# A change to a kernel

A Trainium2 kernel in raw Bass. Each change is traced through the code before it is run; then its result is given, and at the end why.

## The inputs

From the reference program:

~~~python
D_MODEL = 1024
BATCH = 1
SEQ = 256
DEPTH = 2
DEC_BATCH = 8
DEC_SEQ = 4
PAST_LEN = 1024
PAGE_SIZE = 128
HEAD_DIM = 64
ROT_DIM = HEAD_DIM // 4
ROPE_THETA = 500000.0
NORM_EPS = 1e-6
SCALE = HEAD_DIM ** -0.5
NEG_INF = -1e30
TINY = 1e-30
FORCE = 1e9
DIL_PATTERNS = ((128, 1), (512, 4), (2048, 16))
N_DIL = len(DIL_PATTERNS)
A_HEADS = 8
A_KV = 2
A_REP = A_HEADS // A_KV
A_WIDTH = A_HEADS * HEAD_DIM
A_QBLOCK = 128
B_WIDTH = D_MODEL // 2
CONV_W = 3
C_HEADS = 8
C_KV = 2
C_REP = C_HEADS // C_KV
C_WIDTH = C_HEADS * HEAD_DIM
CMP_LEN = 32
CMP_STRIDE = 16
CMP_HIDDEN = 2 * HEAD_DIM
SLC_BLOCK = 64
SLC_TOP = 16
WIN_C = 512
BAND = 128
C_QBLOCK = 64
N_NSA_ROWS = 4
N_BRANCH = 3
IN_NAMES = tuple(n for n, _ in IN_SPLITS)
IN_OFFSETS = tuple(int(v) for v in np.cumsum([w for _, w in IN_SPLITS])[:-1])
N_IN = sum(w for _, w in IN_SPLITS)
kernel_name = 'hybrid_dilated_conv_nsa_decoder_step'
~~~

The reference program's inputs, by name, type and shape:

~~~text
x_prompt: float32 [1, 256, 1024]
x_sample: float32 [8, 4, 1024]
cache_dil1_kv: float32 [2, 8, 128, 2, 2, 64]
cache_dil4_kv: float32 [2, 8, 512, 2, 2, 64]
cache_dil16_kv: float32 [2, 8, 1024, 2, 2, 64]
cache_win_kv: float32 [2, 8, 512, 2, 2, 64]
state_conv: float32 [2, 8, 2, 512]
cache_nsa_kv: float32 [2, 80, 128, 4, 2, 64]
page_table: int32 [8, 8]
norm_g: float32 [2, 1024]
w_in: float32 [2, 1024, 9752]
conv_w: float32 [2, 3, 512]
cmp_pe_k: float32 [2, 32, 64]
cmp_pe_v: float32 [2, 32, 64]
cmp_wk1: float32 [2, 2048, 128]
cmp_wk2: float32 [2, 128, 64]
cmp_wv1: float32 [2, 2048, 128]
cmp_wv2: float32 [2, 128, 64]
w_up_a: float32 [2, 512, 1024]
w_up_b: float32 [2, 512, 1024]
w_up_c: float32 [2, 512, 1024]
w_out: float32 [2, 1024, 1024]
final_norm_g: float32 [1024]
~~~

## The kernel

This version passes the check below. Parts that the changes do not touch are left out, as marked.

~~~python
import concourse.bass as bass
from concourse import mybir
import collections
import itertools
import numpy as np
FP32 = mybir.dt.float32
BF16 = mybir.dt.bfloat16
I32 = mybir.dt.int32
R32 = mybir.dt.float32r
ALU = mybir.AluOpType
ACT = mybir.ActivationFunctionType
AX = mybir.AxisListType
P = 128
D_MODEL = 1024
KT = D_MODEL // P
DEPTH = 2
SEQ = 256
REQ = 8
NEW = 4
NS = REQ * NEW
T = SEQ + NS
PROMPT_STORES = 3
POOL_PAGES = 15
POOL_PAGES_FIRST = 8
NEW_STORES = 6
PAST = 1024
PAGE = 128
PAGES = PAST // PAGE
HD = 64
HALF_ROT = 8
THETA = 500000.0
KV = 2
REP = 4
HEADS = KV * REP
EPS = 1e-6
NEG = -1e30
SCALE = HD ** -0.5
WIDTH = 512
WT = WIDTH // P
CMP_LEN, CMP_STRIDE, SLC = 32, 16, 64
NCP = (SEQ - CMP_LEN) // CMP_STRIDE + 1
NROW = (SEQ // 2 + 16) // 8
POS_ROW = SEQ // 2 // 8
NCS = (PAST - CMP_LEN) // CMP_STRIDE + 1
NBLK = PAST // SLC
NPH = (REQ * PAGES * 5) // 4
D1, D4, D16, WIN = 128, 512, 1024, 512
K16 = D16 // 16 * NEW
HB = 2
RB = REQ // HB
PARTS = (P, P, NS)
TOK0 = (0, P, 2 * P)
G_TOK = 7
KEYED = ("d1", "d4", "d16", "win", "slc")
NK = len(KEYED)
VW = NK * P
VCOL = {n: P * i for i, n in enumerate(KEYED)}
A_TYPES = ("d1", "d4", "d16")
STEP = 4
CLASS = SEQ // STEP
A_KEYS = SEQ + 2 * CLASS
TOGETHER = (("A", 0), ("A", 1), ("C", 0))
FILLS_BANK = (("C", 1, REP - 1),)
TILES = [("k", t) for t in KEYED] + [("cmp", 0), ("cmp", 1)] + [("q", t, r) for t in range(4) for r in range(REP)] + \
        [("v", t) for t in KEYED]
V_SLC = TILES.index(("v", "slc"))
V_FIRST, K_SLC = TILES.index(("v", "d1")), TILES.index(("k", "slc"))
RAW_AFTER = {("q", 2, 0): ("k", 0, 1), ("q", 3, 0): ("q", 0, 1), ("v", "d1"): ("q", 1, 1), ("v", "slc"): ("k", 1, 0)}
ROPE_AT = {4: ("k", 0, 0), 5: ("k", 1, 0), 7: ("k", 0, 1)} | {9 + 4 * t + 2 * h: ("q", t, h) for t in range(4) for h in range(2)}
ROPE_LATER = {{4: 6, 5: 7, 7: 8}.get(i, i): z for i, z in ROPE_AT.items()}
SPLIT_AHEAD = 3
WARM_UP = 9
NORM_AT = {10 + 2 * i: i for i in range(KT)}
MIX = P + K16 + 3 * NS
S_MIX, S_WIN = D4, D4 + MIX
S_WNEW = S_WIN + WIN
S_SNEW = S_WNEW + NS
S_SLC = S_SNEW + NS
S_CMP = S_SLC + PAST
S_ALL = S_CMP + 64
MASK_COLS = dict(a=2 * A_KEYS, c=256, cmp0=256, cmp1=256, sd4=D4, smix0=MIX, smix1=MIX, swin=WIN,
                 smisc0=P, smisc1=P)
def mask_at():
    at, out = 0, {}
    for name, n in MASK_COLS.items():
        out[name] = (at, at + n)
        at += n
    return out, at
class Now:
    layer = 0
def of_layer(key, layer):
    return (Now.layer if layer is None else layer, key)
class Signal:
    def __init__(self, nc, name, keys, by=1):
        self.sem, self.by, self.name = nc.alloc_semaphore(name), by, name
        self.place = {k: i + 1 for i, k in enumerate(keys)}
        assert len(self.place) == len(keys), name
        self.raised = 0
    def inc(self, key, layer=None):
        self.raised += 1
        assert self.place[of_layer(key, layer)] == self.raised, (self.name, key)
        return self.sem, self.by
    def at(self, key, layer=None):
        return self.sem, self.by * self.place[of_layer(key, layer)]
class Ring:
    def __init__(self, nc, name, keys, n, by=1, parts=lambda key: 1, free=True, first=0, given=(), restart=False,
# ... lines 107 to 109 left out
        self.full = [nc.alloc_semaphore(f"{name}{b}_full") for b in range(n)]
        self.free = [nc.alloc_semaphore(f"{name}{b}_free") for b in range(n)] if free else None
        self.released = set()
        self.slot, self.nth, self.fills, self.last = {}, {}, {}, {}
# ... lines 114 to 122 left out
    def buf(self, key, layer=None):
        return self.slot[of_layer(key, layer)]
    def fill(self, key, layer=None):
        return self.full[self.buf(key, layer)], self.by
    def is_full(self, key, layer=None):
        return self.full[self.buf(key, layer)], self.by * self.fills[of_layer(key, layer)]
    def release(self, key):
        k = of_layer(key, None)
        assert k not in self.released, k
        self.released.add(k)
        return self.free[self.slot[k]], 1
    def is_free(self, key):
        return self.free[self.buf(key)], self.nth[of_layer(key, None)] - 1
    def is_used(self, key, layer=None):
        return self.free[self.buf(key, layer)], self.nth[of_layer(key, layer)]
    def before(self, key):
        return self.last[of_layer(key, None)]
def wait(eng, sem_value):
    if sem_value[1] > 0:
        eng.wait_ge(*sem_value)
def by_class(z):
    lead = " ".join("pqr"[0:len(z.shape) - 1])
    return z.rearrange(f"{lead} (m c) -> {lead} c m", c=STEP)
def prompt_units():
    return [(br, qt, r) for br in "AC" for qt in range(2) for r in range(REP)]
FEATS = [("za", kt) for kt in range(WT)] + [("zc", kt) for kt in range(WT)] + \
        [(kind, kt) for kt in range(WT) for kind in ("h", "c", "b", "zb")]
def unit_types(u):
    return ("slc", "win") if u[0] == "C" else A_TYPES
def unit_chunks(u):
    if u[0] == "A":
        return [("d1", 0), ("d1", 1), ("d4 and d16", u[1])]
    return [(t, kb) for t in unit_types(u) for kb in range(u[1] + 1)]
def unit_turns(u):
    pieces = [(i, g) for i in range(len(unit_chunks(u))) for g in range(KV)]
    return [pieces[j:j + 4] for j in range(0, len(pieces), 4)]
def turns_in(u):
    return range(len(unit_turns(u)))
def steps(layer):
    out = []
    def splits(item, *quarters):
        return [(kind, item, q) for q in quarters for kind in ("round", "split")]
    def of_tile(kind, n):
        return (kind, ("tok", n // 4) if n < len(TILES) else ("feat", 0), n % 4)
    def tile_splits(*places):
        return [of_tile(kind, n) for n in places for kind in ("round", "split")]
# ... lines 169 to 193 left out
    def next_feat():
        n = len(FEATS) - len(feats)
        return [("feat",) + feats.pop(0)] + ([("pages", 0)] if n == 20 else [("pages", 1), ("pages", 2)] if n == 23 else [])
    coming = {kind: iter(range(SPLIT_AHEAD, len(FEATS))) for kind in ("round", "split")}
    def ahead(kind):
        return [(kind, ("feat", n // 4), n % 4) for n in itertools.islice(coming[kind], 1)]
# ... lines 200 to 222 left out
    def piece(*between):
        z = next(done)
        ends = z[3] and z[0:3] != (1, 1, 1)
        hpost, htail, ahead = [("hpost",) + z[0:3]] * ends, [("htail",) + z[0:3]] * ends, begin()
        if z[0:3] in ((0, 1, 1), (1, 0, 1)):
            return [("hid",) + z, *between] + hpost + ahead[0:1] + htail + ahead[1:]
        return [("hid",) + z, *between] + hpost + ahead + htail
# ... lines 230 to 276 left out
def start(layer, i):
    return [(layer, ("start", i))] + [(layer, ("square", i))] * (layer > 0)
def program_steps():
    halves = lambda layer, q: [(layer, (kind, ("tok", 0), q)) for kind in ("round", "split")]
    out = []
    for c in range(KT):
        out += start(0, c) + [(0, ("square", z)) for z in {2: (0, 1)}.get(c, ())] + [(0, ("first", c))]
        out += [(0, ("square", c - 2))] * (c >= 4)
    for layer in range(DEPTH):
        out += steps(layer)
        for i in range(KT):
            early = {i: [(layer, (kind, ("down", 1), i - 1)) for kind in ("round", "split")] for i in range(1, 5)}
            if layer + 1 < DEPTH:
                early |= {5: halves(layer + 1, 0), 6: halves(layer + 1, 1), 7: [(layer + 1, ("round", ("tok", 0), 2))]}
            out += early.get(i, [])[0:1] + [(layer, ("down", i // 4, i % 4))]
            out += start(layer + 1, i)[::-1 if layer + 1 == DEPTH else 1] + early.get(i, [])[1:2]
    return out + [(DEPTH, ("root",)), (DEPTH, ("spread",))] + [(DEPTH, ("y", i)) for i in range(KT // 2)]
def trunk_program(nc, a, o):
    ALL = program_steps()
    STEPS = [s for layer, s in ALL if layer == 0]
    LAYERS = range(DEPTH)
    UNITS = prompt_units()
    MASK, NMASK = mask_at()
    SBUF_BASE = -(-nc.sbuf_base // 32) * 32
    of = lambda *kinds: [s for s in STEPS if s[0] in kinds]
    all_of = lambda *kinds: [(layer, s) for layer, s in ALL if s[0] in kinds]
    layered = lambda keys: [(layer, k) for layer in LAYERS for k in keys]
    place, row_end = {}, [0]
    def sb(name, shape, dt=FP32):
        place[name] = row_end[0]
        n = int(np.prod(shape[1:])) * (2 if dt == BF16 else 4)
        row_end[0] += -(-n // 32) * 32
        return nc.alloc_sbuf_tensor_at(name, shape, dt, offset=SBUF_BASE + place[name])
    def rounded(name, shape, tail="_r"):
        return nc.alloc_sbuf_tensor_at(name + tail, shape, R32, offset=SBUF_BASE + place[name])
    x = sb("x", [P, KT, T])
    gT = sb("gT", [P, DEPTH + 1, KT])
    ones = sb("ones", [P, P])
    ident = sb("ident", [P, P])
# ... lines 316 to 331 left out
    xnT = sb("xnT", [P, KT, T])
# ... lines 333 to 369 left out
    ROWS = NROW - 1
# ... lines 371 to 375 left out
    PT = sb("PT", [P, 2, 768])
# ... lines 377 to 382 left out
    xg = short[:, 0:KT * T].rearrange("p (k n) -> p k n", k=KT)
    rnB, total = short[:, KT * T:(KT + 1) * T], short[:, (KT + 1) * T:(KT + 1) * T + 3 * P]
# ... lines 385 to 418 left out
    def col(at, n=1):
        return small[:, at:at + n]
    rn, eps = col(0, 3), col(3)
# ... lines 422 to 435 left out
    ps = [nc.alloc_psum_tensor(f"bank{i}", [P, 512], FP32) for i in range(8)]
# ... lines 437 to 444 left out
        elif k in ("proj", "gc", "feat", "gkc", "kc", "vc", "gate", "up", "down", "imp", "impsum") and not in_turn_bank(s):
# ... lines 446 to 466 left out
    PJ = Ring(nc, "proj_bank", pj_keys, 2)
    TR = Ring(nc, "turn_bank", tr_keys, 2)
    SC = Ring(nc, "score_bank", sc_keys, 2)
    O = Ring(nc, "out_bank", o_keys, 2)
    PTR = Ring(nc, "probT", pt_keys, 3, free=False)
    pj = lambda k: ps[PJ.buf(k)]
    tr = lambda k: ps[2 + TR.buf(k)]
# ... lines 474 to 485 left out
    def pt_place(u, j):
        if u[0:2] in TOGETHER:
            return (four_heads_far if j else four_heads)[:, :, u[2], :]
        return PTp[:, 512 * j:512 * (j + 1)].rearrange("p (b n) -> p b n", n=P)
# ... lines 490 to 492 left out
    BIG = Ring(nc, "big", layered(big_keys), 3, by=16, free=False, first=2, given=[(0, ("tok", 0)), (0, ("tok", 1))], restart=True)
    gate_keys = [("gate", fh, i) for fh in range(2) for i in range(3)] + [("down", nh) for nh in range(2)]
    up_keys = [("up", fh, i) for fh in range(2) for i in range(3)]
    GW = Ring(nc, "gate_weights", layered(gate_keys), 2, by=16, parts=lambda key: key != gate_keys[0], free=False, restart=True)
    UW = Ring(nc, "up_weights", layered(up_keys), 2, by=16, free=False, restart=True)
# ... lines 498 to 502 left out
    def ring_of(k):
        return GW if k in gate_keys else UW if k in up_keys else BIG
    def bigb(k, big=big):
        if k in up_keys:
            return big[2][:, 2048 * UW.buf(k):2048 * (UW.buf(k) + 1)]
        return big[ring_of(k).buf(k)][:, :]
    def low(k):
        return bigb(k, big_r)
    def halves_of(k):
        return {(2, UW.buf(k, 0))} if k in up_keys else {(ring_of(k).buf(k, 0), h) for h in range(2)}
    def place_used_by(layer, k):
        sooner = [(z, j) for z in range(layer + 1) for j in (loads if z < layer else loads[0:loads.index(k)])]
        latest = {half: [z for z in sooner if half in halves_of(z[1])][-1:] for half in halves_of(k)}
        return sorted({z[0] for z in latest.values() if z}, key=sooner.index)
    split_keys = [k for k in big_keys if k[0] in ("tok", "feat")]
    def high_buf(k):
        return (gate_keys if k in gate_keys else split_keys).index(k) % 2
    def high(k):
        if k in up_keys:
            return kvp_r[:, 1 - UW.buf(k), :]
        return paged_r[high_buf(k)][:, :]
    FIRST_GATE = [qTC_high[:, :], kvp_r[:, 1, 0:1024], kvp_r[:, 0, 0:1024], kvp_r[:, 0, 1024:2048]]
    def high_part(k, q):
        return FIRST_GATE[q] if k == gate_keys[0] else split_part(high(k), k, q)
    def split_part(z, k, q):
        n = z.shape[1] // 4
        return z[:, n * q:n * (q + 1)]
    def high_used_by(layer, k):
        for keys in (gate_keys, up_keys, split_keys):
            if k in keys and keys.index(k) >= 2:
                return layer, keys[keys.index(k) - 2]
        if k in split_keys and layer:
            return layer - 1, gate_keys[-2 + high_buf(k)]
        return None
    both = lambda *key: [key + (h,) for h in range(2)]
    page_keys = sum([both("cmp", which, hb) for hb in range(HB) for which in range(2)], []) + both("slc", 0, 0) + \
        both("slc", 0, 1) + both("slc", 1, 0) + both("slc", 1, 1)
    PAGE_PLACES = [paged[0], paged[1], big[0]]
    PAGE_SLOTS = {("cmp", 0, 0): 1, ("cmp", 1, 0): 0, ("cmp", 0, 1): 1, ("cmp", 1, 1): 0, ("slc", 0, 0): 2,
                  ("slc", 0, 1): 1, ("slc", 1, 0): 3, ("slc", 1, 1): 0}
    HALF = RB * PAGES // 2
    def page_share(key, z):
        mine = range(HALF * key[3], HALF * (key[3] + 1))
        if key[0:3] == ("slc", 1, 1):
            return [i for i in mine if (i % 4 != 3) == (z == 0)]
        n = POOL_PAGES_FIRST if key[0:3] == ("cmp", 0, 0) else POOL_PAGES
        return [i for i in mine if (i % 2 == 0 and i < 2 * n) == (z == 0)]
    PG = [Ring(nc, f"pages_{who}", layered(page_keys), 8, by=16, parts=lambda key, z=z: len(page_share(key, z)),
               free=False, slots=lambda key: 2 * PAGE_SLOTS[key[0:3]] + key[3])
          for z, who in enumerate(("pool", "sp"))]
    def page_parts(piece):
        hb, kind, bp, lh = piece
        low = piece_rows(paged_r[PAGE_SLOTS[("cmp", kind, hb)]], piece)
        high = page_high[PIECES.index(piece) % 2].rearrange("p (m n) -> p m n", m=16)
        return [z.rearrange("p m (l n) -> p m l n", l=4) for z in (high, low)]
    def piece_rows(z, piece):
        _, _, bp, lh = piece
        rows = z[:, 2048 * bp:2048 * (bp + 1)].rearrange("p (m n) -> p m n", m=16)
        return rows[:, :, 64 * lh:64 * (lh + 1)]
    def piece_high(piece):
        return page_high[PIECES.index(piece) % 2].rearrange("p (m n) -> p m n", m=16)
    first_values = [long[:, 0:2048], x[:, :, :].rearrange("p k n -> p (k n)")[:, 0:2048]]
    def request_pages(key, b):
        half = first_values[b // 2] if key[0:3] == ("slc", 1, 0) else PAGE_PLACES[PAGE_SLOTS[key[0:3]]][:, 2048 * (b // 2):2048 * (b // 2 + 1)]
        return half.rearrange("p (b g n) -> p b g n", b=RB // 2, g=PAGES)[:, b % 2, :, :]
# ... lines 568 to 581 left out
    ROPED = [s[1:] for s in of("rope")]
# ... lines 583 to 593 left out
    HIDDEN = [s[0:4] for s in of("ghidt", "hid") if s[0] == "ghidt" or s[4] == 1]
    PIECES = [s[1:] for s in of("hid")]
# ... lines 596 to 611 left out
    dchain = nc.alloc_semaphore("dve_link")
    stored, stored_new = nc.alloc_semaphore("prompt_stored"), nc.alloc_semaphore("new_stored")
    copied = nc.alloc_semaphore("caches_copied")
    x_in = [nc.alloc_semaphore(f"x{i}_in") for i in range(KT // 2)]
    first_rounded, first_split = (Signal(nc, "first_rows_" + z, all_of("first")) for z in ("rounded", "split"))
    FIRST_ROWS = ((0, 1), (1, 2), (2, 3), (3, 4), (4, 6), (6, 8))
    first_in = [nc.alloc_semaphore(f"first_rows{i}_in") for i in range(len(FIRST_ROWS))]
    second_in = [nc.alloc_semaphore(f"second_weights{q}_in") for q in range(4)]
    by_row = lambda z: z.rearrange("p (c q n) -> p c q n", c=KT, q=4)
    first_raw, first_high, first_low = by_row(bigb(("tok", 0))), by_row(high(("tok", 0))), by_row(low(("tok", 0)))
    by_row_ready = sig("norm_factor_by_row", ["all"])
    g_in, const_in, late_in = [nc.alloc_semaphore(n) for n in ("norm_g_in", "constants_in", "late_constants_in")]
    FIRST = gate_keys[0]
    first_gate_in = [nc.alloc_semaphore(f"quarter_{i}_of_first_gate_in") for i in range(4)]
    x_kept = nc.dram_tensor("x_kept", [P, KT, T], FP32).ap()
    x_stored, x_back = nc.alloc_semaphore("x_stored"), nc.alloc_semaphore("x_back")
    set_up, ones_ready, y_ready, y_out = [nc.alloc_semaphore(n) for n in ("set_up", "ones_ready", "y_ready", "y_out")]
    tanhs = [s for s in STEPS if s[0] == "gate" or (s[0] == "feat" and s[1][0] == "z")]
    tanh_slot = {s: i % 4 for i, s in enumerate(tanhs)}
    def tanh_free(s):
        i = tanhs.index(s)
        if i < 4:
            return None
        before = tanhs[i - 4]
        return PJ.is_used(before if before[0] == "feat" else ("up",) + before[1:])
    def pt_full(key):
        return TR.is_used(key + (len(unit_turns(key[1])) - 1,) if key[0] == "pturn" else key)
    def unit_used(u):
        return O.is_full(("o",) + u[0:2]) if u in FILLS_BANK else pv_done.at(("pv", u))
    def pt_place_free(u):
        if u == UNITS[0]:
            return normed.at(("norm", KT - 1))
        if u[2] and u[0:2] in TOGETHER:
            return None, 0
        if u[2]:
            return unit_used(UNITS[UNITS.index(u) - 1])
        return O.is_full(("o", "A", 0) if u == ("A", 1, 0) else ("o", "A", 1))
    def pt_used(layer, key):
        if key[2] == "slc1":
            return O.is_full(("o", "s", key[1]), layer)
        return pv_done.at(("spv",) + key[1:], layer)
    def pt_free(key):
        before = PTR.before(key)
        return pt_used(*before) if before else (None, 0)
# ... lines 656 to 669 left out
    def pages_used(layer, key):
        kind, which, hb, h = key
        if kind == "cmp":
            return PJ.is_full(("hid", hb, which, h), layer)
        return O.is_full(("o", "s", hb), layer) if which else SC.is_full(("sscore", hb, "slc1"), layer)
    SROWS = {"d4": (("A",), [(P * c, P) for c in range(4)]),
# ... lines 676 to 681 left out
    SOFT = {"A": (0, 0, S_WIN, ("d4", "mix")), "cmp": (1, S_CMP, NCS, ("cmp",)),
            "win": (2, S_WIN, WIN + NS, ("win", "new")), "slc": (3, S_SNEW, NS + PAST, ("new", "slc0", "slc1"))}
    TOPS = {"A": col(211, 2), "cmp": col(213), "win": col(214, 2), "slc": col(208, 3)}
    SMASKED = {"d4": [(0, 0, D4, "sd4", 0, "A", 0)], "mix": [(S_MIX, 0, MIX, "smix%d", 0, "A", 1)],
               "win": [(S_WIN, 0, WIN, "swin", 0, "win", 0)], "cmp": [(S_CMP, 0, NCS, "smisc%d", 2 * NS, "cmp", 0)],
               "new": [(S_WNEW, 0, NS, "smisc%d", 0, "win", 1), (S_SNEW, NS, NS, "smisc%d", NS, "slc", 2)]}
    def conv_window(y):
        return y[:, SEQ + 2:SEQ + 2 + 6 * REQ].rearrange("p (b t) -> p b t", t=6)
    CONSTS = [(rot_c[:, :], a["rot_c"]), (rot_s[:, :], a["rot_s"]), (ident[:, :], a["ident"])]
    LATE = [(page_no[:, :], a["page_table"]), (identb[:, :], a["identb"]), (masks[:, :], a["masks"]),
# ... lines 692 to 694 left out
    def page_numbers(queue, z):
        queue.wait_ge(late_in, 16 * len(LATE))
        mine = [sorted({i for key in page_keys if key[2] == hb for i in page_share(key, z)}) for hb in range(HB)]
        return [{i: queue.value_load(page_no[0:1, hb * RB * PAGES + i:hb * RB * PAGES + i + 1], min_val=0,
                                     max_val=NPH - 1) for i in mine[hb]} for hb in range(HB)]
    def load_pages(queue, key, z, numbers):
        kind, which, hb, h = key
        if kind == "cmp" and hb == 0:
            queue.wait_ge(*big_used(Now.layer, split_keys[which - 2]))
        elif key[0:3] == ("slc", 0, 0):
            queue.wait_ge(*big_used(Now.layer, ("kA", 1)))
        elif key[0:3] == ("slc", 1, 0):
            queue.wait_ge(*PJ.is_full(("hid", 1, 0, 1)))
        else:
            queue.wait_ge(*pages_used(*PG[z].before(key)))
        for i in page_share(key, z):
            b, g = divmod(i, PAGES)
            src = a["pool"][Now.layer, bass.ds(numbers[hb][i], 1), :, which + 2 * (kind == "slc"), :]
            queue.dma_start(request_pages(key, b)[:, g, :], src.rearrange("a p n -> (a p) n")).then_inc(*PG[z].fill(key))
    with nc.Block() as block:
        @block.sync
        def _(sp):
            Now.layer = 0
            def load_x(i):
                sp.dma_start(x[:, 2 * i:2 * i + 2, :], a["x"][:, 2 * i:2 * i + 2, :]).then_inc(x_in[i], 16)
            def load_first(i):
                cols = slice(512 * FIRST_ROWS[i][0], 512 * FIRST_ROWS[i][1])
                sp.dma_start(bigb(("tok", 0))[:, cols], a["w_first"][:, cols]).then_inc(first_in[i], 16)
            def load_second(q):
                sp.dma_start(split_part(bigb(("tok", 1)), ("tok", 1), q), split_part(a["w_tok"][0, 1], ("tok", 1), q))\
                    .then_inc(second_in[q], 16)
# ... lines 726 to 736 left out
            for dst, src in CONSTS:
                sp.dma_start(dst, src).then_inc(const_in, 16)
            for layer in LAYERS:
                Now.layer = layer
                n_copies, layer_loads = 0, []
                copies = [(n, b) for n in ("dil1", "dil4", "dil16", "win") for b in range(REQ)]
                def load_first_gate(q):
                    sp.dma_start(split_part(bigb(FIRST), FIRST, q), split_part(a["w_gate"][layer, 0, 0], FIRST, q))\
                        .then_inc(first_gate_in[q], 16)
                def copy_cache(name, b):
                    old, new = a["cache_" + name], o["kept_" + name]
                    n = old.shape[2]
                    src = old[layer, b, NEW:n, :].rearrange("n c -> (n c)").rearrange("(s e) -> s e", s=16)
                    dst = new[layer, b, 0:n - NEW, :].rearrange("n c -> (n c)").rearrange("(s e) -> s e", s=16)
                    sp.dma_start(dst, src).then_inc(copied, 16)
                for key in loads:
                    if (layer, key) == (0, ("feat", 0)):
# ... lines 754 to 763 left out
                    if key == ("gate", 0, 0):
                        sp.wait_ge(*pages_used(layer, ("slc", 0, 0, 1)))
                    elif key == ("gate", 1, 0):
                        sp.wait_ge(*pages_used(layer, ("slc", 1, 0, 1)))
                        sp.dma_start(x[:, :, :], a["x"] if layer == 0 else x_kept).then_inc(x_back, 16)
                    for user in place_used_by(layer, key):
                        sp.wait_ge(*big_used(*user))
                    if (layer, key) == (0, ("tok", 0)):
                        continue
# ... lines 773 to 800 left out
                    else:
                        sp.dma_start(dst, src).then_inc(*ring_of(key).fill(key))
                    if kind == "tok":
                        while layer_loads:
                            sp.dma_start(*layer_loads.pop(0)).then_inc(layer_in.sem, 16)
                    if key == ("feat", 5):
                        sp.wait_ge(*SC.is_full(("score", ("A", 1, REP - 1), KV - 1)))
                        sp.dma_start(long[:, :], a["w1"][layer]).then_inc(*w1_in.inc("all"))
                    if n_copies < len(copies) and key not in (("tok", 0), ("tok", 1), ("tok", 2)):
                        for _ in range(3 if kind == "feat" else 2):
                            if n_copies < len(copies):
                                copy_cache(*copies[n_copies])
                                n_copies += 1
                assert n_copies == len(copies)
            for i in range(KT // 2):
                sp.wait_ge(y_ready, i + 1)
                sp.dma_start(o["y"][:, 2 * i:2 * i + 2, :], xnT[:, 2 * i:2 * i + 2, :]).then_inc(y_out, 16)
            sp.wait_ge(copied, 16 * DEPTH * len(copies))
            sp.wait_ge(y_out, 16 * (KT // 2))
        @block.gpsimd
        def _(pool):
            Now.layer = 0
            for i in range(KT):
                s = ("square", i)
                pool.wait_ge(*squared.at(s))
                if i == 0:
                    nc.gpsimd.tensor_copy(total[:, 0:T], squared_x[0][:, 0:T]).then_inc(*summed.inc(s))
                else:
                    pool.wait_ge(*summed.at(("square", i - 1)))
                    nc.gpsimd.tensor_tensor(total[:, 0:T], total[:, 0:T], squared_x[i % 4][:, 0:T], ALU.add)\
                        .then_inc(*summed.inc(s))
            pool.wait_ge(*BIG.is_full(("tok", 2), 0))
            for dst, src in LATE:
                pool.dma_start(dst, src).then_inc(late_in, 16)
            numbers = page_numbers(pool, 0)
            def store(dst, src, done=stored_new):
                pool.dma_start(dst, src).then_inc(done, 16)
                return 1
            n_stores, n_new = 0, 0
            for layer, s in ALL:
                Now.layer = layer
                k = s[0]
                if (layer, s) == (1, ("root",)):
                    pool.wait_ge(*PJ.is_used(("down", 1, 3), 0))
                    pool.dma_start(x_kept, x[:, :, :]).then_inc(x_stored, 16)
                elif s == ("rope", "k", 0, 1):
                    pool.wait_ge(*roped.at(("k", 0, 1)))
                    n_stores += store(o["keys_prompt"][layer], kT[:, :, :], stored)
                    n_new += store(o["keys_new"][layer], kTn[:, :, :])
                elif k == "rnt":
                    pool.wait_ge(*inverted.at(("root",)))
                    fresh = rnB[0:1, SEQ:T].unsqueeze(1).to_broadcast([1, P // NS, NS])
                    nc.gpsimd.tensor_copy(rn_rows[:, 0:P].rearrange("p (j t) -> p j t", t=NS), fresh)
# ... lines 854 to 857 left out
                elif k == "pairs":
                    pool.wait_ge(*PJ.is_used(("proj", TILES.index(("cmp", 1)))))
                    n_stores += store(o["raw_rows"][layer], raw_cmp, stored)
                elif s == ("vturn", 0):
                    for j in (3, 0):
                        pool.wait_ge(*TR.is_used(("vturn", j)))
                    n_stores += store(o["values_prompt"][layer], v_prompt, stored)
                    for i in range(len(A_TYPES)):
                        n_new += store(o["values_new"][layer][:, P * i:P * (i + 1)], v_stack[NS * i:NS * (i + 1), :])
                    n_new += store(o["values_new"][layer][:, VCOL["win"]:VW], v_new[:, VCOL["win"]:VW])
                elif k == "scale" and s[1][0] == "C":
                    u = s[1]
                    slot = UNITS.index(u) % 2
                    nk = P * (u[1] + 1)
                    pool.wait_ge(*weighed.at(u))
                    for z in range(2):
                        for g in range(KV):
                            part = prob[:, slot, g, nk * z:nk * (z + 1)]
                            last = nc.gpsimd.tensor_scalar(part, part, rec[slot][:, 2 * z + g:2 * z + g + 1], None, ALU.mult)
                    last.then_inc(*c_scaled.inc(u))
                elif k == "pages":
                    if s[1] == 1:
                        pool.wait_ge(*u_state.at("all"))
                        n_new += store(o["conv_state_out"][layer], ustate[:, :, :])
                    for page_key in page_keys[2 * s[1]:2 * s[1] + 2] if s[1] < 2 else page_keys[4:]:
                        load_pages(pool, page_key, 0, numbers)
            assert n_stores == PROMPT_STORES * DEPTH and n_new == NEW_STORES * DEPTH
            pool.wait_ge(stored, 16 * n_stores)
            pool.wait_ge(stored_new, 16 * n_new)
        @block.tensor
        def _(pe):
            mm = nc.tensor.matmul
            def precise(out, lhs, rhs, n, weights, quarter, ready=None):
                pe.wait_ge(*split_done.at(("split", weights, quarter)))
                for c in range(n):
                    if ready:
                        pe.wait_ge(*ready(c))
                    (lh, ll), (rh, rl) = lhs(c), rhs(c)
                    for i, (l, r) in enumerate(((lh, rh), (lh, rl), (ll, rh))):
                        last = mm(out, l, r, start=(c == 0 and i == 0), stop=(c == n - 1 and i == 2))
                return last
            def parts_of(key, q4):
                n = WT if key in up_keys else KT
                return [z.rearrange("p (k n) -> p k n", k=n) for z in (high_part(key, q4), split_part(low(key), key, q4))]
            def transposes(key, parts):
                wait(pe, TR.is_free(key))
                for i, (out, in_) in enumerate(parts):
                    n = in_.shape[0]
                    last = nc.tensor.transpose(out, in_, ident[0:n, 0:n])
                last.then_inc(*TR.fill(key))
            pe.wait_ge(ones_ready, 1)
            for _ in range(WARM_UP):
                mm(ps[7][:, 0:P], ones[:, :], ones[:, :], start=True, stop=True)
            for layer, s in ALL:
                Now.layer = layer
                k = s[0]
                if k == "root":
                    pe.wait_ge(set_up, 7)
                    wait(pe, TR.is_free(s))
                    if layer < DEPTH:
                        pe.wait_ge(*summed.at(("square", KT - 1)))
                        mm(tr(s)[:, 0:T], ones[:, :], total[:, 0:T], start=True, stop=True).then_inc(*TR.fill(s))
                        continue
                    pe.wait_ge(*summed.at(("square", KT - 2)))
                    for n, part in enumerate((total, squared_x[(KT - 1) % 2])):
                        if n:
                            pe.wait_ge(*squared.at(("square", KT - 1)))
                        for tt in range(3):
                            last = mm(tr(s)[:, tt:tt + 1], part[:, P * tt:P * (tt + 1)], ones[:, 0:1],
                                      start=(n == 0 and tt == 0), stop=(n == 1), skip_group_check=True)
                    last.then_inc(*TR.fill(s))
                elif k == "rnt":
                    pe.wait_ge(*inverted.at(("root",)))
                    pe.wait_ge(const_in, 16 * len(CONSTS))
                    pe.wait_ge(*by_row_ready.at("all"))
                    rows = [rnB[0:1, 0:P], rnB[0:1, P:SEQ]] + [rn_rows[:, P * i:P * (i + 1)] for i in range(STEP + 1)]
                    transposes(s, [(tr(s)[:, i:i + 1], z) for i, z in enumerate(rows)])
                elif k == "spread":
                    pe.wait_ge(*inverted.at(("root",)))
                    wait(pe, TR.is_free(s))
                    for tt, n in enumerate(PARTS):
                        last = mm(tr(s)[:, P * tt:P * tt + n], rn[:, tt:tt + 1].to_broadcast([P, P]), ident[:, 0:n],
                                  start=True, stop=True, skip_group_check=True)
                    last.then_inc(*TR.fill(s))
                elif k == "first":
                    c = s[1]
                    four = [("proj", q) for q in range(4)]
                    pe.wait_ge(*first_rounded.at(s))
                    pe.wait_ge(*x_split.at(("start", c)))
                    for z in (xg_high, xg_low):
                        for q in range(4):
                            mm(proj_bank(four[q])[:, 0:T], first_high[:, c, q, :], z[:, c, :], start=(c == 0 and z is xg_high),
                               stop=False)
                    pe.wait_ge(*first_split.at(s))
# ... lines 952 to 1178 left out
                    def q(t, b=None):
                        return qblk[:, t, hb, :] if b is None else qblk[:, t, hb, 32 * b:32 * (b + 1)]
                    def add(out, qs, ks):
                        return mm(out, qs, ks, start=True, stop=True, skip_group_check=True)
# ... lines 1183 to 1309 left out
        def _(act):
            f = nc.scalar.activation
            act.dma_start(gT[:, :, :], a["norm_g"]).then_inc(g_in, 16)
            act.wait_ge(set_up, 7)
            for layer, s in ALL:
                Now.layer = layer
                k = s[0]
                if k == "start":
# ... lines 1318 to 1324 left out
                    else:
                        act.wait_ge(*PJ.is_used(("down", i // 4, i % 4), layer - 1))
                    f(xg_high[:, i, :] if layer < DEPTH else xg[:, i, :], x[:, i, :], ACT.Identity,
                      scale=gT[:, layer, i:i + 1]).then_inc(*x_rounded.inc(s))
                elif k == "square":
                    i = s[1]
                    if layer == DEPTH:
                        act.wait_ge(*PJ.is_used(("down", i // 4, i % 4), layer - 1))
                    slots = 2 if layer else 4
                    if i >= slots:
                        act.wait_ge(*summed.at(("square", i - slots if layer == 0 else max(i - 2, 1))))
                    f(squared_x[i % slots][:, 0:T], x[:, i, :], ACT.Square).then_inc(*squared.inc(s))
                elif k == "root":
                    act.wait_ge(*TR.is_full(s))
                    dst, src = (rnB, tr(s)[:, 0:T]) if layer < DEPTH else (rn, tr(s)[:, 0:3])
                    f(dst, src, ACT.Sqrt, bias=eps, scale=1.0 / D_MODEL).then_inc(*TR.release(s))
                elif k == "rnt":
                    act.wait_ge(*TR.is_full(s))
                    f(rn, tr(s)[:, 0:3], ACT.Copy)
                    f(rn_class, tr(s)[:, 3:3 + STEP], ACT.Copy)
                    for h in range(2):
                        rows = slice(CLASS * h, CLASS * (h + 1))
                        last = f(rn_tile[rows, :], tr(s)[rows, 3 + h:3 + STEP:2], ACT.Copy)
                    last.then_inc(*TR.release(s))
                elif k == "nround":
                    act.wait_ge(*normed.at(("norm", s[1])))
                    f(xnT_high[:, s[1], :], xnT[:, s[1], :], ACT.Copy).then_inc(*norm_rounded.inc(s))
                elif k == "proj" and TILES[s[1]][0] != "cmp":
                    i = s[1]
# ... lines 1354 to 1359 left out
                    if kind == "v" and i != V_SLC:
# ... lines 1361 to 1363 left out
                        else:
                            f(v_win, pj(s)[:, 0:SEQ], ACT.Copy)
                        f(v_fresh[:, NS * t:NS * (t + 1)], pj(s)[:, SEQ:T], ACT.Copy).then_inc(*PJ.release(s))
                        continue
                    f(dst, proj_bank(s)[:, 0:T], ACT.Copy, scale=SCALE if kind == "q" else 1.0)\
# ... lines 1369 to 1416 left out
                elif k == "first":
                    c = s[1]
                    act.wait_ge(first_in[[first <= c < end for first, end in FIRST_ROWS].index(True)], 16)
                    f(first_high[:, c, :, :], first_raw[:, c, :, :], ACT.Copy).then_inc(*first_rounded.inc(s))
                elif k == "gc":
                    act.wait_ge(*PJ.is_full(s))
                    f(gcT, pj(s)[:, 0:T], ACT.Copy).then_inc(*PJ.release(s))
                elif k == "gct":
                    act.wait_ge(*TR.is_full(s))
# ... lines 1426 to 1428 left out
                elif k == "feat":
                    kind, kt = s[1:]
                    if kind == "h":
                        act.wait_ge(*PJ.is_full(s))
                        if kt:
                            act.wait_ge(*PJ.is_used(("feat", "c", kt - 1)))
                        f(hsb[:, :], pj(s)[:, 0:T], ACT.Copy).then_inc(*PJ.release(s))
                    elif kind[0] == "z":
                        act.wait_ge(*PJ.is_full(s))
# ... lines 1438 to 1467 left out
                elif k == "ghid":
                    act.wait_ge(*PJ.is_full(s))
                    f(g_rows, pj(s)[:, 0:P], ACT.Copy).then_inc(*PJ.release(s))
                elif k == "ghidt":
                    act.wait_ge(*TR.is_used(s))
                    f(g_hidt, g_hidp, ACT.Tanh, scale=0.5).then_inc(*hid_tanh.inc(s))
                elif k == "wround":
# ... lines 1475 to 1482 left out
                    at = 2048 * kind + 1024 * part
                    f(W1_HIGH[kind][part], long[:, at:at + 1024], ACT.Copy).then_inc(*w1_rounded.inc(s[1:]))
                elif k == "pround":
                    n = PIECES.index(s[1:])
# ... lines 1487 to 1513 left out
                elif k == "vc":
                    act.wait_ge(*PJ.is_full(s))
                    f(vcs[s[1]], pj(s)[:, 0:2 * P], ACT.Copy, scale=0.5).then_inc(*PJ.release(s))
                elif k == "cscore":
                    qt = s[1]
                    act.wait_ge(*SC.is_used(s))
                    f(cprob, cprob, ACT.Exp).then_inc(*cexpd.inc(qt))
                elif k == "cturn":
                    act.wait_ge(*TR.is_full(s))
                    f(cpt(s[1]), tr(s)[:, 0:256], ACT.Copy).then_inc(*TR.release(s))
                elif k == "sturn":
                    act.wait_ge(*TR.is_full(s))
# ... lines 1526 to 1529 left out
                    n, cols = parts[0][1], P * len(parts)
                    f(ptb(s)[0:n, 0:cols], tr(s)[0:n, 0:cols], ACT.Copy).then_inc(*TR.release(s))
                elif k == "osplit":
                    i = s[1]
# ... lines 1534 to 1536 left out
                    elif i == 1:
                        act.wait_ge(*b_ready.at(WT - 1))
                    f(oT_high[i], oT[i][:, :, :], ACT.Copy).then_inc(*o_rounded.inc(i))
                elif k == "sexp":
                    _, hb, what = s
# ... lines 1542 to 1555 left out
        def _(dve):
            v = nc.vector
            v.memset(eps, EPS).then_inc(set_up, 1)
            v.memset(ones[:, :], 1.0).then_inc(ones_ready, 1)
            v.memset(qblk[:, :, :, :], 0.0).then_inc(set_up, 1)
            v.memset(kcz[:, :, :], 0.0).then_inc(set_up, 1)
            for rows in PTc:
                v.memset(rows[:, :], 0.0).then_inc(set_up, 1)
            v.memset(gct[:, :, :], 0.0).then_inc(set_up, 1)
            v.memset(v_padded, 0.0).then_inc(set_up, 1)
            dve.wait_ge(set_up, 7)
            n_link = [0]
            def link(ins):
                n_link[0] += 1
                ins.then_inc(dchain, 1)
                dve.wait_ge(dchain, n_link[0])
            def split(high, low, full):
                link(v.tensor_copy(high, full))
                return v.tensor_tensor(low, full, high.bitcast(FP32), ALU.subtract)
            SWAP = [i ^ HALF_ROT if i < 2 * HALF_ROT else i for i in range(32)]
            def turn_pairs(part, turned):
                n = part.shape[1]
                cos, sin = (rot_n[:, z, :].unsqueeze(1).to_broadcast([P, n, T]) for z in range(2))
                link(v.stream_shuffle(turned, part, SWAP))
                v.tensor_tensor(turned, turned, sin, ALU.mult)
                link(v.tensor_tensor(part, part, cos, ALU.mult))
                return part, turned
            a_mask, c_mask = [masks[:, MASK[z][0]:MASK[z][1]].rearrange("p (t n) -> p t n", n=n)
                              for z, n in (("a", A_KEYS), ("c", 256))]
            def masked_max(out, scores, mask, nk, top):
                out, scores = (z.rearrange("p (t n) -> p t n", n=nk) for z in (out, scores))
                return v.tensor_tensor_reduce(out, scores, mask, 1.0, -3e38, ALU.add, ALU.max, top)
            for layer, s in ALL:
# ... lines 1589 to 1610 left out
                elif k == "root":
                    dve.wait_ge(*TR.is_used(s))
                    if layer < DEPTH:
                        v.reciprocal(rnB, rnB).then_inc(*inverted.inc(s))
                        dve.wait_ge(*inverted.at(s))
                        continue
                    v.reciprocal(rn, rn).then_inc(*inverted.inc(s))
                elif k == "rots":
                    if layer == 0:
# ... lines 1620 to 1622 left out
                elif k == "proj" and TILES[s[1]][0] == "cmp":
                    dve.wait_ge(*PJ.is_full(s))
                    v.tensor_tensor(raw_cmp[:, TILES[s[1]][1], :], pj(s)[:, 0:T], rnB, ALU.mult).then_inc(*PJ.release(s))
                elif k == "norm":
                    i = s[1]
                    v.scalar_tensor_tensor(xnT[:, i, :], x[:, i, :], gT[:, layer, i:i + 1], rnB, ALU.mult, ALU.mult)\
                        .then_inc(*normed.inc(s))
                elif k == "nlow":
                    i = s[1]
                    dve.wait_ge(*norm_rounded.at(("nround", i)))
                    v.tensor_tensor(xnT_low[:, i, :], xnT[:, i, :], xnT_high[:, i, :].bitcast(FP32), ALU.subtract)\
                        .then_inc(*xn_split.inc(i))
                elif k == "y":
                    two = slice(2 * s[1], 2 * s[1] + 2)
                    dve.wait_ge(*TR.is_full(("spread",)))
                    v.tensor_tensor(xnT[:, two, :], xg[:, two, :],
                                    tr(("spread",))[:, 0:T].unsqueeze(1).to_broadcast([P, 2, T]), ALU.mult)\
                        .then_inc(y_ready, 1)
                elif k == "split":
                    item, q = s[1:]
                    h_part, l_part, full = high_part(item, q), *(split_part(z, item, q) for z in (low(item), bigb(item)))
                    dve.wait_ge(*high_done.at(("round", item, q)))
                    v.tensor_tensor(l_part, full, h_part.bitcast(FP32), ALU.subtract)\
                        .then_inc(*split_done.inc(s))
                elif k == "first":
                    c = s[1]
# ... lines 1649 to 2020 left out
def constants():
# ... lines 2022 to 2025 left out
    def rot(pos):
        ang = pos.astype(f)[:, None] * inv[None, :]
        cos, sin = np.cos(ang).astype(f), np.sin(ang).astype(f)
        return np.concatenate([cos, cos], 1), np.concatenate([-sin, sin], 1)
# ... lines 2030 to 2061 left out
    ok = np.concatenate([(near >= 0) & (near <= 128), np.tile(far >= 0, (STEP, 1)),
                         np.tile((far >= 0) & (far % 16 == 0), (STEP, 1))], 1)
# ... lines 2064 to 2066 left out
    for qt in range(2):
        ok = (CMP_STRIDE * n + CMP_LEN - 1 <= row[:, None] + P * qt) & (n < NCP)
        m["cmp%d" % qt] = np.tile(ok, (1, HEADS))
# ... lines 2070 to 2087 left out
SPLITS = dict(q_a=3 * WIDTH, k_a=384, v_a=384, z_a=WIDTH, h_b=WIDTH, b_b=WIDTH, c_b=WIDTH, z_b=WIDTH, q_c=WIDTH,
              kv_c=768, g_c=24, z_c=WIDTH, g_merge=3 * D_MODEL)
def tiles(w, n):
    d, kk, cols = w.shape
    m = min(n, P)
    return np.ascontiguousarray(w.reshape(d, kk // P, P, cols // n, n // m, m).transpose(0, 3, 2, 4, 1, 5)
                                .reshape(d, cols // n, P, kk // P * n))
def layouts(x_prompt, x_sample, cache_dil1_kv, cache_dil4_kv, cache_dil16_kv, cache_win_kv, state_conv, cache_nsa_kv,
            page_table, norm_g, w_in, conv_w, cmp_pe_k, cmp_pe_v, cmp_wk1, cmp_wk2, cmp_wv1, cmp_wv2, w_up_a, w_up_b,
            w_up_c, w_out, final_norm_g):
    A = {}
    D = DEPTH
# ... lines 2100 to 2105 left out
    def by_rep(w):
        return w.reshape(D, D_MODEL, KV, REP, HD).transpose(0, 1, 3, 2, 4).reshape(D, D_MODEL, WIDTH)
# ... lines 2108 to 2140 left out
    def keys(*ks):
        z = np.concatenate(ks, 2).reshape(D, HB, RB, -1, P)
        return z.transpose(0, 1, 4, 2, 3)
    def values(*vs):
        z = np.concatenate(vs, 2).reshape(D, HB, RB, -1, P, P)
        return z.transpose(0, 1, 4, 2, 3, 5).reshape(D, HB, P, RB, -1)
# ... lines 2147 to 2159 left out
OUTS = {"y": (P, KT, T), "conv_state_out": (DEPTH, P, WT, 2 + 2 * REQ), "keys_prompt": (DEPTH, P, NK, SEQ),
# ... lines 2161 to 2164 left out
def kernel(**inputs):
# ... lines 2166 to 2171 left out
    a = {k[3:]: nc.dram_tensor(k, v.shape, mybir.dt.from_np(v.dtype), kind="ExternalInput").ap()
         for k, v in arrays.items()}
    o = {k: nc.dram_tensor("out_" + k, shape, FP32, kind="ExternalOutput").ap() for k, shape in OUTS.items()}
# ... lines 2175 to 2191 left out
    def rows(*zs):
        z = np.stack(zs, 2)
        return z.reshape(DEPTH, z.shape[1], len(zs), KV, HD)
# ... lines 2195 to 2206 left out
~~~

## The check

Each version is built for the chip and then run in the instruction-level simulator with its race detector on. The run must end, and the outputs must be finite and agree with the reference within bounds. A version can fail by a data race, a semaphore race, a deadlock, NaN or inf, wrong values, a read of memory that it has not written, or a refusal by the build. The simulator fills memory that was never written with NaN and refuses most reads of bytes that still belong to an earlier tile.

## Change 1, to the kernel above

~~~diff
--- before.py
+++ after.py
@@ -69,7 +69,9 @@
 ROPE_AT = {4: ("k", 0, 0), 5: ("k", 1, 0), 7: ("k", 0, 1)} | {9 + 4 * t + 2 * h: ("q", t, h) for t in range(4) for h in range(2)}
 ROPE_LATER = {{4: 6, 5: 7, 7: 8}.get(i, i): z for i, z in ROPE_AT.items()}
 SPLIT_AHEAD = 3
-WARM_UP = 9
+WARM_UP, BEFORE_LAST, BETWEEN = 9, 2, 3
+Y_PARTS = [(0, 2), (2, 4), (4, 6), (6, 7)]
+Y_POOL = [(7, 8)]
 NORM_AT = {10 + 2 * i: i for i in range(KT)}
 MIX = P + K16 + 3 * NS
 S_MIX, S_WIN = D4, D4 + MIX
@@ -290,7 +292,7 @@
                 early |= {5: halves(layer + 1, 0), 6: halves(layer + 1, 1), 7: [(layer + 1, ("round", ("tok", 0), 2))]}
             out += early.get(i, [])[0:1] + [(layer, ("down", i // 4, i % 4))]
             out += start(layer + 1, i)[::-1 if layer + 1 == DEPTH else 1] + early.get(i, [])[1:2]
-    return out + [(DEPTH, ("root",)), (DEPTH, ("spread",))] + [(DEPTH, ("y", i)) for i in range(KT // 2)]
+    return out + [(DEPTH, ("root",)), (DEPTH, ("spread",))] + [(DEPTH, ("y", i)) for i in range(len(Y_PARTS))]
 def trunk_program(nc, a, o):
     ALL = program_steps()
     STEPS = [s for layer, s in ALL if layer == 0]
@@ -625,7 +627,8 @@
     first_gate_in = [nc.alloc_semaphore(f"quarter_{i}_of_first_gate_in") for i in range(4)]
     x_kept = nc.dram_tensor("x_kept", [P, KT, T], FP32).ap()
     x_stored, x_back = nc.alloc_semaphore("x_stored"), nc.alloc_semaphore("x_back")
-    set_up, ones_ready, y_ready, y_out = [nc.alloc_semaphore(n) for n in ("set_up", "ones_ready", "y_ready", "y_out")]
+    set_up, ones_ready, y_ready, y_out, y_pool_ready, spread_again, spread_copied = \
+        [nc.alloc_semaphore(n) for n in ("set_up", "ones_ready", "y_ready", "y_out", "y_of_pool_ready", "spread_again", "spread_copied")]
     tanhs = [s for s in STEPS if s[0] == "gate" or (s[0] == "feat" and s[1][0] == "z")]
     tanh_slot = {s: i % 4 for i, s in enumerate(tanhs)}
     def tanh_free(s):
@@ -812,11 +815,11 @@
                                 copy_cache(*copies[n_copies])
                                 n_copies += 1
                 assert n_copies == len(copies)
-            for i in range(KT // 2):
+            for i, (start, end) in enumerate(Y_PARTS):
                 sp.wait_ge(y_ready, i + 1)
-                sp.dma_start(o["y"][:, 2 * i:2 * i + 2, :], xnT[:, 2 * i:2 * i + 2, :]).then_inc(y_out, 16)
+                sp.dma_start(o["y"][:, start:end, :], xnT[:, start:end, :]).then_inc(y_out, 16)
             sp.wait_ge(copied, 16 * DEPTH * len(copies))
-            sp.wait_ge(y_out, 16 * (KT // 2))
+            sp.wait_ge(y_out, 16 * (len(Y_PARTS) + len(Y_POOL)))
         @block.gpsimd
         def _(pool):
             Now.layer = 0
@@ -881,6 +884,9 @@
                         n_new += store(o["conv_state_out"][layer], ustate[:, :, :])
                     for page_key in page_keys[2 * s[1]:2 * s[1] + 2] if s[1] < 2 else page_keys[4:]:
                         load_pages(pool, page_key, 0, numbers)
+            pool.wait_ge(spread_copied, 1)
+            for start, end in Y_POOL:
+                nc.gpsimd.tensor_tensor(xnT[:, start, :], xg[:, start, :], rnB, ALU.mult).then_inc(y_pool_ready, 1)
             assert n_stores == PROMPT_STORES * DEPTH and n_new == NEW_STORES * DEPTH
             pool.wait_ge(stored, 16 * n_stores)
             pool.wait_ge(stored_new, 16 * n_new)
@@ -921,6 +927,8 @@
                     pe.wait_ge(*summed.at(("square", KT - 2)))
                     for n, part in enumerate((total, squared_x[(KT - 1) % 2])):
                         if n:
+                            for _ in range(BEFORE_LAST):
+                                mm(ps[7][:, 0:P], ones[:, :], ones[:, :], start=True, stop=True)
                             pe.wait_ge(*squared.at(("square", KT - 1)))
                         for tt in range(3):
                             last = mm(tr(s)[:, tt:tt + 1], part[:, P * tt:P * (tt + 1)], ones[:, 0:1],
@@ -933,12 +941,18 @@
                     rows = [rnB[0:1, 0:P], rnB[0:1, P:SEQ]] + [rn_rows[:, P * i:P * (i + 1)] for i in range(STEP + 1)]
                     transposes(s, [(tr(s)[:, i:i + 1], z) for i, z in enumerate(rows)])
                 elif k == "spread":
+                    for _ in range(BETWEEN):
+                        mm(ps[7][:, 0:P], ones[:, :], ones[:, :], start=True, stop=True)
                     pe.wait_ge(*inverted.at(("root",)))
                     wait(pe, TR.is_free(s))
                     for tt, n in enumerate(PARTS):
                         last = mm(tr(s)[:, P * tt:P * tt + n], rn[:, tt:tt + 1].to_broadcast([P, P]), ident[:, 0:n],
                                   start=True, stop=True, skip_group_check=True)
                     last.then_inc(*TR.fill(s))
+                    for tt, n in enumerate(PARTS):
+                        last = mm(ps[7][:, P * tt:P * tt + n], rn[:, tt:tt + 1].to_broadcast([P, P]), ident[:, 0:n],
+                                  start=True, stop=True, skip_group_check=True)
+                    last.then_inc(spread_again, 1)
                 elif k == "first":
                     c = s[1]
                     four = [("proj", q) for q in range(4)]
@@ -1338,6 +1352,12 @@
                     act.wait_ge(*TR.is_full(s))
                     dst, src = (rnB, tr(s)[:, 0:T]) if layer < DEPTH else (rn, tr(s)[:, 0:3])
                     f(dst, src, ACT.Sqrt, bias=eps, scale=1.0 / D_MODEL).then_inc(*TR.release(s))
+                elif k == "spread":
+                    act.wait_ge(spread_again, 1)
+                    f(rnB, ps[7][:, 0:T], ACT.Copy).then_inc(spread_copied, 1)
+                    for i, (start, end) in enumerate(Y_POOL):
+                        act.wait_ge(y_pool_ready, i + 1)
+                        act.dma_start(o["y"][:, start:end, :], xnT[:, start:end, :]).then_inc(y_out, 16)
                 elif k == "rnt":
                     act.wait_ge(*TR.is_full(s))
                     f(rn, tr(s)[:, 0:3], ACT.Copy)
@@ -1633,10 +1653,10 @@
                     v.tensor_tensor(xnT_low[:, i, :], xnT[:, i, :], xnT_high[:, i, :].bitcast(FP32), ALU.subtract)\
                         .then_inc(*xn_split.inc(i))
                 elif k == "y":
-                    two = slice(2 * s[1], 2 * s[1] + 2)
+                    part = slice(*Y_PARTS[s[1]])
                     dve.wait_ge(*TR.is_full(("spread",)))
-                    v.tensor_tensor(xnT[:, two, :], xg[:, two, :],
-                                    tr(("spread",))[:, 0:T].unsqueeze(1).to_broadcast([P, 2, T]), ALU.mult)\
+                    v.tensor_tensor(xnT[:, part, :], xg[:, part, :],
+                                    tr(("spread",))[:, 0:T].unsqueeze(1).to_broadcast([P, part.stop - part.start, T]), ALU.mult)\
                         .then_inc(y_ready, 1)
                 elif k == "split":
                     item, q = s[1:]
~~~

### Trace

1. Hunks in order.
- Constants: `BEFORE_LAST` = 2, `BETWEEN` = 3, `Y_PARTS` of four ranges, `Y_POOL = [(7, 8)]`.
- `program_steps`: `y` steps counted by `len(Y_PARTS)`.
- Three new semaphores: `y_pool_ready`, `spread_again`, `spread_copied`.
- SP: stores of `xnT` follow `Y_PARTS`; the final `y_out` wait changes.
- Pool: after its loop, waits `spread_copied`, multiplies `xg[:, 7, :]` by `rnB` into `xnT[:, 7, :]`.
- PE `root` at layer 2: two extra matmuls into `ps[7]`.
- PE `spread`: three extra matmuls into `ps[7]`, then a second spread into `ps[7][:, 0:288]` with `spread_again`.
- ACT: new `spread` branch copies `ps[7]` to `rnB`, then issues the store of slice 7.
- DVE `y`: slices of `Y_PARTS`, broadcast width 2 or 1.

2. Step list and coverage. `KT // 2` = 4 and `len(Y_PARTS)` = 4, so there are still y steps 0 to 3. DVE writes k = 0-1, 2-3, 4-5, 6. Pool writes 7. The union is 0 to 7 with no overlap. At y step 3, `part.stop - part.start` = 1, so output `[P, 1, 288]`, input `[P, 1, 288]` and the broadcast `[P, 1, 288]` agree. Shapes hold.

3. SP counts. Trip 0 waits `y_ready` >= 1 and stores 0:2; trip 2 waits 3 and stores 4:6; trip 3 waits 4 and stores 6:7. DVE's four instructions each add 1. SP never touches slice 7, so it does not depend on Pool there. The final wait is 16 * (4 + 1) = 80. SP issues 4 stores (64) and ACT issues 1 (16), total 80. Could two queues sharing `y_out` make an ambiguous wait? The only wait printed on it is for the full total, which no subset of the five DMAs can meet. The Trainium skill's DMA page warns about a partial threshold met by a later DMA; no partial threshold stands here.

4. Name shadowing. `start` is also the function used by `program_steps`. The new loops bind `start` inside the SP, Pool and ACT bodies. A Python name assigned in a body is local throughout it; do the bodies call `start(...)` earlier? The printed SP, Pool and ACT text does not; it uses only the string `"start"`. `program_steps` has its own scope. ACT's `i` is assigned in each branch before use.

5. PE `root` at layer 2. Order: wait `summed` for square 6; n = 0 gives three matmuls on `tr(s)` from `total`; n = 1 first issues two matmuls to `ps[7][:, 0:128]`, then waits `squared` for square 7, then accumulates. The accumulation has its open group in `tr(s)`, which is `ps[2 + TR.buf]`, bank 2 or 3. Could `start=True` on bank 7 clear it? The Trainium skill's PSUM page limits a clear to the output's own bank, so bank 2 or 3 keeps its bits.

6. Does anything still read bank 7 there? Four two-slot rings occupy eight banks: PJ is 0-1, TR is 2-3; the places of SC and O are in omitted lines, so bank 7 may belong to O. PE has just passed `summed` for square 6. ACT's square 6 at layer 2 waited `PJ.is_used(("down", 1, 2), 1)`, which follows the release of a down projection, itself downstream of attention outputs. Readers of the layer 1 attention banks on ACT come earlier in ACT's queue than square 6, and those on DVE feed the down product. The page on PSUM gives ScalarE and VectorE strict FIFO queues. The printed projection banks for `down` are PJ. No late reader of bank 7 appears.

7. PE `spread`. The three matmuls precede the `inverted` wait and write bank 7 columns 0:128 again. Their operand is `ones`, ready since `ones_ready`. TensorE matmuls start and complete in program order, so these writes precede the second spread. The first spread writes `tr(s)` and increments `TR.fill(s)`. The second writes bank 7 columns 0:128, 128:256, 256:288, using `rn[:, tt:tt + 1]` and `ident[:, 0:n]`, with `start=True`. All 288 columns are written before `last` adds `spread_again`. `rn` was reciprocated by DVE behind `inverted`, and nothing rewrites it afterwards.

8. Bank conflict between DVE and PE: DVE reads `tr(("spread",))` in bank 2 or 3 while PE writes bank 7. ACT reads bank 7 only after `spread_again` >= 1, and PE has no work after it. The two concurrent readers, DVE and ACT, are on different banks.

9. ACT's write to `rnB`. `rnB` is `short[:, 2304:2592]`, `xg` is `short[:, 0:2304]`, `total` starts at 2592. So the copy spoils neither `xg`, which DVE is reading, nor `total`. Does an older user of those bytes remain? PE passed `inverted`, incremented by DVE after its layer 2 root wait, itself after ACT's root and PE's root matmuls. Thus earlier DVE, ACT and PE work is behind `spread_again`. Even if the unseen `squared_x` shared those bytes, its PE reads finished in root. Other aliases of `short` are in omitted lines; Pool's older work on prompt probabilities fed the attention outputs through `c_scaled`.

10. Pool's product. `rnB` is written by ACT, ordered by `spread_copied`. `xg[:, 7, :]` is written in ACT's `start` 7 step at layer 2, since `xg` is the destination when `layer == DEPTH`. The list reversal puts square 7 then start 7, both before `root` and `spread` on ACT, so the later completion covers it. `xnT[:, 7, :]` had layer 1 readers on ACT (`nround`), DVE (`nlow`) and possibly PE; all sit before the same chain. All three operands are SBUF, 128 partitions, fp32, no PSUM, so Pool may use them. Its output reaches ACT's store through `y_pool_ready` >= 1.

11. Possible cycle. PE needs DVE's reciprocal; ACT needs PE; Pool needs ACT; ACT's store needs Pool; SP needs both DMA groups. Pool waits `spread_copied` before `stored` and `stored_new`, while SP, PE, ACT and DVE do not wait on those two in printed lines. Its page loads and `x_kept` store precede the new wait in its loop. No edge returns to PE or DVE, so the chain ends.

12. ACT's `spread` branch is a new `elif`; `("spread",)` occurs once, at layer 2. No ring release is added, and `spread_again` has one increment against one wait. Three more semaphores are allocated; the total cannot be formed from the printed lines, so this stays a small residual risk.

13. Weighing. No certain or possible fault was met. The riskiest access is PE's unguarded write of bank 7 in `root`, closed by `pe.wait_ge(*summed.at(("square", KT - 2)))` together with ACT's wait on the down release. Next is `rnB`, closed by `pool.wait_ge(spread_copied, 1)` and the chain from `spread_again`. The forecast is a pass, with reserve for hidden aliases and bank assignments.

Verdict before the run: it passes the check (chance of passing: 89 in 100).

### Result

The version passed the check. It also gave the right result on a Trainium2 chip.

## Why change 1 passed

A near version failed with a data race:

~~~text
PsumBankConflict: PSUM bank conflict (core 0): Activation READ(bank3) and the earlier DVE READ(bank3) both use PSUM bank 3, partitions 0-31, and nothing orders them: the earlier instruction is DVE instruction #1416 and engine Activation is only synchronized with DVE instructions through #1412.
Prior Instruction I-16958 : DVE TensorTensor wait:S[turn_bank1_full]>=62 out=[dt.float32@xnT_69_set+1440:[[2304, 128], [1, 288]]] in=[dt.float32@short_90_set+1440:[[3072, 128], [1, 288]], dt.float32@bank3_set:[[512, 128], [1, 288]]] op=AluOpType.mult  update:S[y_ready]++1
[cut]
~~~

From that version to this one:

~~~diff
--- before.py
+++ after.py
@@ -71,6 +71,6 @@
 SPLIT_AHEAD = 3
 WARM_UP, BEFORE_LAST, BETWEEN = 9, 2, 3
-Y_PARTS = [(0, 2), (2, 4), (4, 5), (5, 6)]
-Y_POOL = [(6, 7), (7, 8)]
+Y_PARTS = [(0, 2), (2, 4), (4, 6), (6, 7)]
+Y_POOL = [(7, 8)]
 NORM_AT = {10 + 2 * i: i for i in range(KT)}
 MIX = P + K16 + 3 * NS
@@ -628,6 +628,6 @@
     x_kept = nc.dram_tensor("x_kept", [P, KT, T], FP32).ap()
     x_stored, x_back = nc.alloc_semaphore("x_stored"), nc.alloc_semaphore("x_back")
-    set_up, ones_ready, y_ready, y_out, y_pool_ready, spread_copied = \
-        [nc.alloc_semaphore(n) for n in ("set_up", "ones_ready", "y_ready", "y_out", "y_of_pool_ready", "spread_copied")]
+    set_up, ones_ready, y_ready, y_out, y_pool_ready, spread_again, spread_copied = \
+        [nc.alloc_semaphore(n) for n in ("set_up", "ones_ready", "y_ready", "y_out", "y_of_pool_ready", "spread_again", "spread_copied")]
     tanhs = [s for s in STEPS if s[0] == "gate" or (s[0] == "feat" and s[1][0] == "z")]
     tanh_slot = {s: i % 4 for i, s in enumerate(tanhs)}
@@ -950,4 +950,8 @@
                                   start=True, stop=True, skip_group_check=True)
                     last.then_inc(*TR.fill(s))
+                    for tt, n in enumerate(PARTS):
+                        last = mm(ps[7][:, P * tt:P * tt + n], rn[:, tt:tt + 1].to_broadcast([P, P]), ident[:, 0:n],
+                                  start=True, stop=True, skip_group_check=True)
+                    last.then_inc(spread_again, 1)
                 elif k == "first":
                     c = s[1]
@@ -1350,6 +1354,6 @@
                     f(dst, src, ACT.Sqrt, bias=eps, scale=1.0 / D_MODEL).then_inc(*TR.release(s))
                 elif k == "spread":
-                    act.wait_ge(*TR.is_full(s))
-                    f(rnB, tr(s)[:, 0:T], ACT.Copy).then_inc(spread_copied, 1)
+                    act.wait_ge(spread_again, 1)
+                    f(rnB, ps[7][:, 0:T], ACT.Copy).then_inc(spread_copied, 1)
                     for i, (start, end) in enumerate(Y_POOL):
                         act.wait_ge(y_pool_ready, i + 1)
~~~

The place where it could most easily have broken is ACT's new read of the spread factor. DVE reads `tr(("spread",))[:, 0:T]` in its `y` steps, and ACT has to fetch the same values for Pool, which cannot read PSUM. In the near version ACT did `act.wait_ge(*TR.is_full(s))` and `f(rnB, tr(s)[:, 0:T], ACT.Copy)`. That wait orders ACT behind PE, but not against DVE. The message reports it: an Activation READ of bank3 against an earlier DVE READ of bank3, DVE instruction #1416, with Activation synchronized only through #1412. The DVE instruction is a one-slice product that raises `y_ready`.

This version has PE write a second copy into `ps[7]` and raise `spread_again`. ACT waits `act.wait_ge(spread_again, 1)` and reads `ps[7][:, 0:T]`, while DVE stays on the turn bank, bank 3 in that message. The two readers are then on different banks and need no order.

The rule is in the message and in the Trainium skill's PSUM page: two different engines on one bank and quadrant at the same time collide, read against read included, so an unordered pair is refused. The change of `Y_PARTS` and `Y_POOL` moves work between the engines and would not by itself separate the readers.

The trace in hindsight. The forecast was right. Step 8 decided it: DVE on the turn bank, ACT on bank 7, "on different banks". Steps 2, 3, 7 and 10 recount correctly: four y steps, 80 on `y_out`, 288 columns, slice 7 written by Pool alone.

Step 8 says ACT reads bank 7 only after `spread_again` and "PE has no work after it"; the printed list has only `y` steps after `spread`, so this holds.

Step 6 rested on left-out lines for the owner of bank 7 and for the instructions that release the down banks. Step 9 rested on them for other aliases of `short`, step 12 for the semaphore total. The pass settles these three for the simulator's race check and the build; the given chip result was also right.

To carry over. When a change gives a second engine a read of a PSUM tile that another engine already reads, check for an order between the two readers or for separate banks; a wait on the producer alone does not order them.
